# A change to a kernel

A Trainium2 kernel in raw Bass. Each change is traced through the code before it is run; then its result is given, and at the end why.

## The inputs

From the reference program:

~~~python
D_MODEL = 1024
BATCH = 1
SEQ = 256
DEPTH = 1
HEAD_DIM = 64
FOX_HEADS = 8
DIFF_HEADS = 4
FOX_WIDTH = FOX_HEADS * HEAD_DIM
DIFF_WIDTH = DIFF_HEADS * 2 * HEAD_DIM
MIX_WIDTH = FOX_WIDTH + DIFF_WIDTH
IN_WIDTH = 3 * FOX_WIDTH + FOX_HEADS + 3 * DIFF_WIDTH
D_FF = ((8 * D_MODEL // 3 + 255) // 256) * 256
BLOCK_Q = 128
EPS = 1e-6
PLE_DIM = 256
SGU_CHUNK = 128
SGU_GROUPS = 8
SGU_WIDTH = D_MODEL
SGU_GROUP_DIM = SGU_WIDTH // SGU_GROUPS
ATT_HEADS = 16
ATT_WIDTH = ATT_HEADS * HEAD_DIM
MOBA_BLOCK = 256
MOBA_TOPK = 3
Q_CHUNK = 64
REL_BUCKETS = 32
REL_MAX_DIST = 1024
D_FF_2 = 4 * D_MODEL
SPLITS = (SGU_WIDTH, SGU_WIDTH, ATT_WIDTH, ATT_WIDTH, ATT_WIDTH, D_MODEL, D_MODEL)
IN_COLS = sum(SPLITS)
_gather_blocks = jax.vmap(jax.vmap(lambda blocks, idx: blocks[idx]))
_drawn_inputs = setup_inputs
def setup_inputs(seed=0):
    out = dict(first_inputs(seed))
    for name, value in second_inputs(seed + 1).items():
        if name != "x":
            out[name + "_2"] = value
    return out
def setup_inputs(seed=0):
    import zlib
    import numpy as np
    out = dict(_drawn_inputs(seed))
    spreads = {}
    factors = {'ln1_g': 8.0,
     'ln2_g': 8.0,
     'b_f': 8.0,
     'fox_qk_g': 8.0,
     'diff_qk_g': 8.0,
     'diff_lam': 3.128,
     'diff_norm_g': 25.732,
     'ln_v_g_2': 41.912,
     'ln_v_b_2': 64.0,
     'norm_ple_g_2': 200.0,
     'norm_mix_g_2': 8.0,
     'b_sgu_spatial_2': 8.0,
     'rel_bias_2': 27.093,
     'norm_ffn_g_2': 8.0,
     'p_2': 8.0,
     'w_ple_gate_2': 8.0,
     'w_ple_proj_2': 8.0}
    for name, (base, spread) in spreads.items():
        noise = np.random.default_rng([zlib.crc32(name.encode()), seed]).standard_normal(out[name].shape)
        drawn = base * np.exp(spread * noise) if base else spread * noise
        out[name] = __import__('jax').numpy.asarray(drawn.astype(out[name].dtype))
    for name, factor in factors.items():
        out[name] = (out[name] * factor).astype(out[name].dtype)
    return out
~~~

## The kernel

This version passes the check below. Parts that the changes do not touch are left out, as marked.

~~~python
from contextlib import ExitStack
from math import exp as _exp
import numpy as np
import concourse.bass as bass
from concourse import mybir
F32 = mybir.dt.float32
F32R = mybir.dt.float32r
ALU = mybir.AluOpType
ACT = mybir.ActivationFunctionType
AX = mybir.AxisListType.X
P = 128
D = 1024
S = 256
TB = S // P
KC = D // P
HD = 64
FOX, DIFF, MOBA = 8, 4, 16
GATE = HD + FOX
W = 512
DFF = 2816
DFF2 = 4096
EPS = 1e-6
MASKED = -1e30
BUCKETS = 32
LAM_INIT = 0.8 - 0.6 * _exp(0.0)
SKEW = 384
RAW, SPL = 5, 3
STAGE = 19820
C_ID, C_MASK, C_ALIBI, C_HOT = 0, 128, 384, 1408
C_ALL = C_HOT + SKEW
V_LN1, V_B1, V_LN2, V_MIX, V_FFN, V_PLE, V_BS, V_QK, V_DN = 0, 8, 24, 32, 40, 48, 56, 64, 68
V_ALL = 69
V_EARLY = V_LN2
V_C = V_ALL + 3
PAIRS = FOX // 2 + DIFF + MOBA // 2
FOX_P, DIFF_P = FOX // 2, DIFF
BETWEEN = {"fox": (2, 1, 2, 1, 2), 1: (2, 1, 2, 1, 1), 2: (3, 1, 1, 0, 1), 3: (2, 0, 2, 0, 1),
           "diff": (2, 0, 1, 0, 1), 7: (1, 0, 1, 0, 2),
           "moba": (2, 0, 1, 0, 1), 8: (2, 0, 1, 0, 0), 15: (2, 1, 1, 1, 1)}
def kind_of(u):
    return "fox" if u < FOX_P else "diff" if u < FOX_P + DIFF_P else "moba"
def plan():
    tiles, slabs, order = [], [], []
    def tile(name, n, chunks, operand, width=W):
        tiles.append(dict(name=name, n=n, K=chunks, operand=operand, width=width))
        return len(tiles) - 1
    def slab(T, weight, col, k0, chunks=4, width=W):
        s = len(slabs)
        slabs.append(dict(weight=weight, row=k0 * P, chunks=chunks, col=col, cols=width))
        return [("piece", dict(T=T, k=k0 + j, slab=s, off=j * width, first=j == 0, last=j == chunks - 1))
                for j in range(chunks)]
    def whole(name, n, weight, col, operand, width=W):
        T = tile(name, n, KC, operand, width)
        return slab(T, weight, col, 0, 4, width) + slab(T, weight, col, 4, 4, width) + [("evac", T)]
    def long(name, n, weight, operand, chunks):
        T = tile(name, n, chunks, operand)
        out = []
        for k0 in range(0, chunks, 4):
            out += slab(T, weight, n * W, k0, min(4, chunks - k0))
        return out + [("evac", T)]
    def halves(name, weight, col, operand, ahead, between, after=()):
        Ts = [tile(name, n, KC, operand) for n in range(2)]
        out = slab(Ts[0], weight, col, 0) + ahead + slab(Ts[1], weight, col + W, 0) + between
        for n, T in enumerate(Ts):
            out += slab(T, weight, col + n * W, 4) + [("evac", T)] + (after[n] if after else [])
        return out
    def insert(items, *at):
        out = list(items)
        for pos, steps in sorted(at, reverse=True, key=lambda x: x[0]):
            out[pos:pos] = steps
        return out
    def attention(us, filler, late=()):
        filler = list(filler)
        def fill(n):
            out = []
            while n > 0 and filler:
                it = filler.pop(0)
                out.append(it)
                n -= it[0] in ("piece", "ada")
            while filler and filler[0][0] not in ("piece", "ada"):
                out.append(filler.pop(0))
            return out
        out = []
        for u in us:
            moba, c = kind_of(u) == "moba", BETWEEN.get(u, BETWEEN[kind_of(u)])
            if u != us[-1]:
                out += [("scores", u + 1)]
            if moba and u != us[0]:
                out += [("back", u - 1)]
            out += fill(c[0]) + [("probsT", (u, 0))] + fill(c[1])
            if u + 2 <= us[-1]:
                out += [("heads", u + 2)]
            out += fill(c[2])
            if kind_of(u) != "diff":
                out += [("probsT", (u, 1))] + fill(c[3])
            out += [("values", u)] + fill(c[4])
        late = filler + list(late)
        if moba:
            out += late[:3] + [("back", us[-1])]
            late = late[3:]
        return out + late
    def turns(kind, n, pairs):
        return [("turn", (kind, n, h)) for h in pairs]
    def parts(kind, n, pairs):
        return [("part", (kind, n, h)) for h in pairs]
    ada = [("ada", j) for j in range(3 * KC)]
    fox = [tile("fox", n, KC, "h") for n in range(2)]
    def column(j):
        return [("col", j), ("part0", j)]
    def rows(j):
        return [("chunk", j), ("rows", j)]
    early = [("split", None)]
    order += [("cond", 0), ("chunk", 0), ("sums0", 0), ("norm", 0), ("rows", 0), ("early", 0), *early, ("xT", 0), *column(0)]
    order += [*rows(1), ("xT", 1), *early, *column(1)]
    for j in range(KC):
        slabs.append(dict(weight="w_in", row=j * P, chunks=1, col=0, cols=2 * W))
        pair = [("piece", dict(T=fox[n], k=j, slab=j, off=n * W, first=n == 0, last=n == 1)) for n in range(2)]
        if j < KC - 2:
            order += [pair[0], *rows(j + 2), pair[1], ("xT", j + 2), *column(j + 2), *early]
            order += {KC - 4: [("setup", 0)], KC - 3: early + [("relbias", 0)]}.get(j, [])
        elif j == KC - 2:
            order += [pair[0], *early, ("vectors", 0)]
            second = pair[1]
        else:
            order += [pair[0], ("evac", fox[0]), second, pair[1], ("evac", fox[1])]
    order += early + [("fgate", 0), ("unit", 0), ("logf", 0), ("unit", 1)]
    now = whole("fox", 2, "w_in", 2 * W, "h")
    order += insert(now, (4, early), (5, [("cum", 0)]), (6, [("heads", 0)]))
    tail = []
    for n in range(3):
        tail += whole("diff", n, "w_in", 3 * W + FOX + n * W, "h")
    tail = insert(tail, (11, [("unit", 2)]), (20, [("unit", 3)]), (23, ada[8:10]))
    wo = [tile("w_out", n, KC, "mix") for n in range(2)]
    fill = slab(wo[0], "w_out", 0, 0) + slab(wo[1], "w_out", W, 0)
    tail += insert(fill, *[(j, [ada[10 + j]]) for j in range(8)])
    order += [("scores", 0), ("heads", 1), ("lam", 0)] + tail[:3]
    tail = tail[3:]
    order += attention(list(range(FOX_P + DIFF_P)), tail, ada[18:20] + [("grow", 0)])
    order += [("diffnorm", 0)] + ada[20:21] + turns("diff", 0, (0, 1)) + ada[21:22]
    order += slab(wo[0], "w_out", 0, 4) + [("evac", wo[0])]
# ... lines 141 to 146 left out
        now = whole("gate", n, "w_gate", n * W, "h", width) + whole("up", n, "w_up", n * W, "h", width)
# ... lines 148 to 180 left out
        now = whole("ff1", n, "w_ff1_2", n * W, "h")
# ... lines 182 to 207 left out
TILES, SLABS, ORDER, TURNS = plan()
assert [p["slab"] for kind, p in ORDER if kind == "piece" and p["first"]] == list(range(len(SLABS)))
LAST_SLAB = {p["T"]: p["slab"] for kind, p in ORDER if kind == "piece"}
STREAM = [it for it in ORDER if it[0] in ("split", "ada", "chunk")]
STREAM_AT = {it: n for n, it in enumerate(STREAM)}
def transfers(it):
    return 2 if it[0] == "chunk" else 1
def spread(ap, n):
    return bass.AP(tensor=ap.tensor, offset=ap.offset, ap=[list(d) for d in ap.ap] + [[0, n]])
def backwards(ap):
    d = [list(x) for x in ap.ap]
    step, n = d[-1]
    return bass.AP(tensor=ap.tensor, offset=ap.offset + step * (n - 1), ap=d[:-1] + [[-step, n]])
def twice(ap):
    d = [list(d) for d in ap.ap]
    return bass.AP(tensor=ap.tensor, offset=ap.offset, ap=[d[0], [0, TB], d[1]])
def slabs_before(step, operand):
    n = 0
    for it in ORDER:
        if it == step:
            return n
        if it[0] == "piece" and it[1]["last"] and TILES[it[1]["T"]]["operand"] == operand:
            n = it[1]["slab"] + 1
    raise ValueError(step)
def turned_head(u, i):
    k = kind_of(u)
    if k == "fox":
        return 2 * u + i
    if k == "diff":
        return FOX + u - FOX_P
    return FOX + DIFF + 2 * (u - FOX_P - DIFF_P) + i
def pair_of_turned(j):
    if j < FOX:
        return j // 2
    if j < FOX + DIFF:
        return FOX_P + j - FOX
    return FOX_P + DIFF_P + (j - FOX - DIFF) // 2
def build(nc, A, out):
    ctx = ExitStack()
    with ctx:
        def sem(name):
            return ctx.enter_context(nc.semaphore(name))
        def sb(name, shape, dt=F32, where=None):
            return (where or ctx).enter_context(nc.sbuf_tensor(name, shape, dt))
        PS = ctx.enter_context(nc.psum_tensor("PS", [P, 8, W], F32))
        skew = nc.dram_tensor("skew_dram", [MOBA, SKEW], F32, kind="Internal")
# ... lines 254 to 261 left out
        aff1 = sb("aff1", [P, 2, S], F32, gg)
        gg.close()
        alibi = sb("alibi", [P, DIFF, 2 * P], F32, g)
        AB = sb("AB", [P, 4, KC], F32, g)
# ... lines 266 to 280 left out
        vec = sb("vec", [V_ALL, P], F32, gg)
        crow = sb("crow", [KC, P], F32, gg)
        lamb = sb("lamb", [P, 4, HD], F32, gg)
        lprod = sb("lprod", [P, 2, HD], F32, gg)
        cond = sb("cond", [P, 2, KC], F32, gg)
        hot = sb("hot", [BUCKETS + 1, SKEW], F32, gg)
        table = sb("table", [BUCKETS + 1, MOBA], F32, gg)
        relrow = sb("relrow", [MOBA, SKEW], F32, gg)
        gg.close()
        gg = ExitStack()
        _ = sb("setup_space", [P, 1472], F32, gg)
        xn1 = sb("xn1", [P, TB, D], F32, gg)
        gg.close()
        gg = ExitStack()
        _ = sb("relrow_space", [P, 1024], F32, gg)
# ... lines 296 to 335 left out
        _ = sb("stage_space", [P, STAGE])
# ... lines 337 to 342 left out
        con = sb("con", [P, C_ALIBI])
        identr = sb("identr", [P, P], F32R)
        col = sb("col", [P, V_C + KC])
        cond32 = sb("cond32", [P, KC, 32])
        sel = sb("sel", [P, 1])
        lam = sb("lam", [P, 6])
# ... lines 349 to 356 left out
        ident = con[:, C_ID:C_ID + P]
# ... lines 358 to 366 left out
        cond_in = sem("cond_in")
# ... lines 368 to 370 left out
        first_done = sem("first_done")
# ... lines 372 to 375 left out
        rows_ps = sem("rows_ps")
        row_in = sem("row_in")
# ... lines 378 to 380 left out
        aff_made = sem("aff_made")
# ... lines 382 to 388 left out
        vec_ps = sem("vec_ps")
        col_made = sem("col_made")
# ... lines 391 to 393 left out
        rel_ps = sem("rel_ps")
        rel_row = sem("rel_row")
# ... lines 396 to 410 left out
        xn_dve = sem("xn_dve")
# ... lines 412 to 488 left out
        pool_step = sem("pool_step")
        def slab_view(t, slot, s):
            m = SLABS[s]
            return t[:, slot, 0:m["chunks"] * m["cols"]]
        def home(s):
            return (s // 2 % SPL, s % 2) if s < KC else ((s - KC // 2) % SPL, 0)
        def split_view(t, s):
            slot, half = home(s)
            return t[:, slot, half * 2 * W:half * 2 * W + SLABS[s]["chunks"] * SLABS[s]["cols"]]
        def slabs_under(s):
            slot, half = home(s)
            under = [e for e in range(s) if home(e)[0] == slot and (e >= KC or s >= KC or home(e)[1] == half)]
            return under[-1] + 1 if under else 0
        def landed(eng, it):
            n = STREAM_AT[it]
            eng.wait_ge(raw_in[n % RAW], 16 * sum(transfers(STREAM[m]) for m in range(n % RAW, n + 1, RAW)))
            return n % RAW
        def bank0(T):
            return 2 * (T % 2)
        def tile_ps(T):
            return PS[:, bank0(T):bank0(T) + TB, 0:TILES[T]["width"]]
        def complete(eng, T):
            if T == 0:
                eng.wait_ge(first_done, 1)
            else:
                eng.wait_ge(gemm_done, LAST_SLAB[T] + 1)
        def by_rows(T):
            return TILES[T]["name"] in ("w_out", "ple") and TILES[T]["n"] == 1
        def rows_complete(eng, T, t):
            if by_rows(T) and t == 0:
                eng.wait_ge(rows_done, 1 if TILES[T]["name"] == "w_out" else 2)
            else:
                complete(eng, T)
        def tile_readers(T):
            name, n = TILES[T]["name"], TILES[T]["n"]
            if name in ("fox", "diff"):
                j = n + (0 if name == "fox" else 3)
                return [(tok_in, j + 1)] + ([(sq_in, n + 1 + (0 if name == "fox" else 2))] if n < 2 else [])
            if name in ("q", "k", "vatt"):
                return [(tok2_in, 2 * ("q", "k", "vatt").index(name) + n + 1)]
            if name in ("w_out2", "ff2"):
                return [(x_done, 2 * ((4 if name == "w_out2" else 6) + n + 1))]
            if name in ("w_out", "down"):
                return [(scaled, 2 * ((0 if name == "w_out" else 2) + n + 1))]
            s, before = {"gate": (r_in, 0), "up": (hid_in, 0), "v": (v_in, 0), "u": (u_in, 0), "ga": (ga_th, 0),
                         "gb": (gb_in, 0), "ff1": (relu_in, 0), "ple_proj": (pp_in, 0), "ple": (ple_th, 0)}[name]
            return [(s, before + n + 1)]
        def turn_bank(q):
            return 4 + (q % 4 if q >= 2 else q % 2)
        def chunk_bank(j):
            return 6 + j % 2
        def row_of(j):
            return mod[:, 0, j % 2 * 256:(j % 2 + 1) * 256]
        def turn_of(key):
# ... lines 543 to 555 left out
        def is_affine(key):
            return key[0] == "norm" and key[1] == 1
        def affine(key):
            h = 2 * (key[2] % 2)
            return affb[:, h:h + 2, :]
        def gain_of(key, c):
            kind, n, h = key
            if kind == "norm" and n >= 2:
                v = (V_MIX, V_FFN, V_PLE)[n - 2] + 2 * h + c
                return col[:, v:v + 1]
            if kind == "diff":
                return col[:, V_ALL + 2:V_ALL + 3]
            return 0.5 if kind == "merge" else None
        def heads_of(u):
            k = kind_of(u)
            if k == "moba":
                c = (u - FOX_P - DIFF_P) * P
                return tok2[:, 0, :, c:c + P], tok2[:, 1, :, c:c + P], 0.125, 1.0, (tok2_in, 4)
            j = 0 if k == "fox" else 3
            c = (u if k == "fox" else u - FOX_P) * P
            gq, gk = (V_ALL, V_QK + 1) if k == "fox" else (V_ALL + 1, V_QK + 3)
            return (tok1[:, j, :, c:c + P], tok1[:, j + 1, :, c:c + P],
                    col[:, gq:gq + 1], col[:, gk:gk + 1], (qk_ready, 2 if k == "fox" else 4))
        def scores_sb(u):
            return (sc2 if kind_of(u) == "moba" else sc1)[:, u % 2]
        def probs_T(u):
            return pt2 if kind_of(u) == "moba" else pt1
        def heads_bank(u):
            return 7 if kind_of(u) == "moba" else 4
        def probs_bank(u, n):
            return (4, 6)[n] if kind_of(u) == "moba" else 6
        def grow_bank(i):
            return (5, 6)[i]
        def squares_of(n, t, h):
            if n in (3, 4):
                return mod[:, t, :]
            return (None, xnb, xnb, None, None, fin)[n][:, t, h * W:(h + 1) * W]
        NSETUP = 6
        NROWS = 10
        QB = ((0, P), (P, 3 * P))
        block = ctx.enter_context(nc.Block())
        @block.sync
        def _(sp):
            sp.dma_start(crow[:, :], A["c"].rearrange("a (r q) -> (a r) q", q=P)).then_inc(cond_in, 16)
            sp.dma_start(con[:, C_ID:C_ID + P], A["constants"][:, C_ID:C_ID + P]).then_inc(cond_in, 16)
            for n, it in enumerate(STREAM):
                if it == ("chunk", 0):
                    sp.dma_start(x[:, :, :], A["x"][0].rearrange("(t p) d -> p t d", p=P)).then_inc(x_in, 16)
                elif it == ("split", 4):
                    for name, v in (("ln2_g", V_LN2), ("norm_mix_g_2", V_MIX), ("norm_ffn_g_2", V_FFN),
                                    ("norm_ple_g_2", V_PLE)):
                        sp.dma_start(vec[v:v + KC, :], A[name].rearrange("a (r q) -> (a r) q", q=P)).then_inc(vec_in, 16)
                    sp.dma_start(vec[V_BS:V_BS + KC, :], A["b_sgu_spatial_2"][0]).then_inc(vec_in, 16)
                elif it == ("split", 3):
                    for name, r in (("fox_qk_g", V_QK), ("diff_qk_g", V_QK + 2)):
                        for h in range(2):
                            sp.dma_start(vec[r:r + 2, h * HD:(h + 1) * HD], A[name][0]).then_inc(vec_in, 16)
                    sp.dma_start(vec[V_DN:V_DN + 1, :], A["diff_norm_g"]).then_inc(vec_in, 16)
                elif it == ("split", 2):
                    for r in (0, HD):
                        sp.dma_start(wfg[:, :, r:r + FOX], A["w_in"][0, :, 3 * W:3 * W + FOX].rearrange("(c p) h -> p c h", p=P)
                                     ).then_inc(gate_w_in, 16)
                if n >= RAW:
                    kind, i = STREAM[n - RAW]
                    if kind == "ada":
                        sp.wait_ge(ada_used, i - KC + 1)
                    elif kind == "chunk":
                        sp.wait_ge(rows_ps, i + 1)
                    else:
                        sp.wait_ge(lo_made, i + 1)
                if it[0] == "chunk":
                    dst = raw[:, n % RAW, :].rearrange("p (k a c) -> p k a c", k=KC, a=2)
                    for a in range(2):
                        c = a * D + it[1] * P
                        sp.dma_start(dst[:, :, a, :], A["w_ada"][0, :, c:c + P].rearrange("(k p) c -> p k c", p=P)
                                     ).then_inc(raw_in[n % RAW], 16)
                    continue
                if it[0] == "ada":
                    pack, k = divmod(it[1], KC)
                    w, dst = A["w_ada"], raw[:, n % RAW, :]
                    src = w[0, k * P:(k + 1) * P, pack * 4 * W:(pack + 1) * 4 * W]
                else:
                    m = SLABS[it[1]]
                    src = A[m["weight"]][0, m["row"]:m["row"] + m["chunks"] * P,
                                         m["col"]:m["col"] + m["cols"]].rearrange("(c p) n -> p c n", p=P)
                    dst = slab_view(raw, n % RAW, it[1]).rearrange("p (c n) -> p c n", c=m["chunks"])
                sp.dma_start(dst, src).then_inc(raw_in[n % RAW], 16)
            for n in range(2 * TB):
                t, h = divmod(n, 2)
                sp.wait_ge(out_made, n + 1)
                sp.dma_start(out[0, t * P:(t + 1) * P, h * W:(h + 1) * W], fin[:, t, h * W:(h + 1) * W]
                             ).then_inc(out_done, 16)
            sp.wait_ge(out_done, 16 * 2 * TB)
        @block.tensor
        def _(pe):
            reader = {}
            def take(*banks):
                for b in banks:
                    for s, v in reader.pop(b, ()):
                        pe.wait_ge(s, v)
            def products(out_ap, pairs):
                for n, (a, b) in enumerate(pairs):
                    last = pe.matmul(out_ap, a, b, start=(n == 0), stop=(n == len(pairs) - 1))
                return last
            def operand_ready(T, k):
                name = TILES[T]["operand"]
                if name == "mix":
                    if k < 4:
                        pe.wait_ge(mix_lo, k + 1)
                    else:
                        pe.wait_ge(turn_lo, TURNS[("diff", 0, (k - 4) // 2)] + 1)
                elif TILES[T]["name"] in ("fox", "diff"):
                    pe.wait_ge(part_lo, k + 1)
                elif name == "p":
                    pe.wait_ge(p_lo, 1)
                elif name == "hid":
                    kind = "hid" if TILES[T]["K"] == DFF // P else "hid2"
                    pe.wait_ge(turn_lo, TURNS[(kind, k // 4, k % 4 // 2)] + 1)
                else:
                    tn = TILES[T]["name"]
                    key = {"gate": ("norm", 1), "up": ("norm", 1),
                           "w_out2": ("merge",), "ff1": ("norm", 3), "ple": ("norm", 4)}.get(tn, ("norm", 2))
                    key = ("merge", k // 4, k % 4 // 2) if key == ("merge",) else (*key, k // 2)
                    pe.wait_ge(turn_lo, TURNS[key] + 1)
            def operand(T, k, t):
                name = TILES[T]["operand"]
                big = hidT1 if TILES[T]["K"] == DFF // P else hidT2
                src = {"h": hT, "mix": mixT, "p": pT, "hid": big}[name]
                return src[:, 0, k, t * P:(t + 1) * P], src[:, 1, k, t * P:(t + 1) * P]
            for it in ORDER:
                kind, i = it
                if kind == "piece":
                    T, k, s, off = i["T"], i["k"], i["slab"], i["off"]
                    width = TILES[T]["width"]
                    if i["first"]:
                        pe.wait_ge(hi_made, s + 1)
                        pe.wait_ge(lo_made, s + 1)
                    if k == 0 and T >= 2:
                        for ready in tile_readers(T - 2):
                            pe.wait_ge(*ready)
                    operand_ready(T, k)
                    def product(k, off, t):
                        wh = split_view(whi, s)[:, off:off + width]
                        wl = split_view(wlo, s)[:, off:off + width]
                        ah, al = operand(T, k, t)
                        o = PS[:, bank0(T) + t, 0:width]
                        end = k == TILES[T]["K"] - 1
                        pe.matmul(o, ah, wh, start=(k == 0), stop=False)
                        pe.matmul(o, ah, wl, start=False, stop=False)
                        return pe.matmul(o, al, wh, start=False, stop=end)
# ... lines 706 to 718 left out
                        last = product(k, off, t)
                    if i["last"]:
                        last.then_inc(gemm_done, 1)
                    elif (T, k) == (0, KC - 1):
                        last.then_inc(first_done, 1)
                elif kind == "cond":
                    pe.wait_ge(cond_in, 32)
                    pe.transpose(PS[:, 5, 0:KC], crow[:, :], ident[0:KC, 0:KC]).then_inc(c_ps, 1)
                    reader[5] = [(c_col, 1)]
                elif kind == "early":
                    pe.wait_ge(early_in, 32)
                    take(5)
                    pe.transpose(PS[:, 5, 0:V_EARLY], vec[0:V_EARLY, :], ident[0:V_EARLY, 0:V_EARLY]).then_inc(early_ps, 1)
                    reader[5] = [(early_col, 1)]
                elif kind == "rows":
                    if i == 0:
                        pe.wait_ge(cond_made, 1)
                    slot = landed(pe, ("chunk", i))
                    b = 4 + i % 2
                    take(b)
                    for k in range(KC):
                        r = 32 * (k % 4)
                        last = pe.matmul(PS[r:r + 32, b, 0:256], cond32[:, k, :], raw[:, slot, k * 256:(k + 1) * 256],
                                         start=k < 4, stop=k >= 4)
                    last.then_inc(rows_ps, 1)
                    reader[b] = [(row_in, i + 1)]
                elif kind == "xT":
                    b = chunk_bank(i)
                    take(b)
                    pe.wait_ge(xn_act, 1)
                    pe.wait_ge(xn_dve, 1)
                    for t in range(TB):
                        pe.transpose(PS[:, b, t * P:(t + 1) * P], xn1[:, t, i * P:(i + 1) * P], ident)
                    reader[b] = [(aff_made, i + 1)]
                elif kind == "col":
                    pe.wait_ge(row_in, i + 1)
                    if i == 0:
                        pe.wait_ge(sel_made, 1)
                    for a in range(2):
                        last = pe.matmul(PS[:, chunk_bank(i), S + a:S + a + 1], row_of(i)[:, a * P:(a + 1) * P], sel[:, :],
                                         start=True, stop=True)
                    last.then_inc(col_ps, 1)
                elif kind == "vectors":
                    pe.wait_ge(vec_in, 16 * NROWS)
                    take(5)
                    pe.transpose(PS[:, 5, 0:V_ALL], vec[:, :], ident[0:V_ALL, 0:V_ALL]).then_inc(vec_ps, 1)
                    reader[5] = [(col_made, 1)]
                elif kind == "relbias":
                    pe.wait_ge(table_set, 1)
                    pe.wait_ge(setup_in, 16 * NSETUP)
                    take(4)
                    pe.matmul(PS[0:MOBA, 4, 0:SKEW], table[:, :], hot[:, :], start=True, stop=True).then_inc(rel_ps, 1)
                    reader[4] = [(rel_row, 1)]
                elif kind == "ada":
                    pack, k = divmod(i, KC)
                    slot = landed(pe, it)
# ... lines 775 to 948 left out
        @block.scalar
        def _(act):
            own = 0
            act.dma_start(vec[V_LN1:V_LN1 + KC, :], A["ln1_g"].rearrange("a (r q) -> (a r) q", q=P)).then_inc(early_in, 16)
            act.dma_start(vec[V_B1:V_B1 + 2 * KC, :], A["b_ada"][:, 0:2 * D].rearrange("a (r q) -> (a r) q", q=P)
                          ).then_inc(early_in, 16)
            def squares(n, h):
                if n == 1:
                    act.wait_ge(rel_out, 16)
                if n in (3, 4):
                    act.wait_ge(sums_made, 4 * (n - 1) + 2 * h)
                for t in range(TB):
                    act.wait_ge(x_done, 2 * (2 * n - 2 + h) + t + 1)
                    act.activation(squares_of(n, t, h), x[:, t, h * W:(h + 1) * W], ACT.Square,
                                   accum_out=nss[:, n, t, h:h + 1]).then_inc(sums_made, 1)
            for it in ORDER:
                kind, i = it
                if kind == "split":
                    slot = landed(act, it)
                    if slabs_under(i):
                        act.wait_ge(gemm_done, slabs_under(i))
                    act.activation(split_view(whi, i), slab_view(raw, slot, i), ACT.Copy).then_inc(hi_made, 1)
                elif kind == "sums0":
                    act.wait_ge(x_in, 16)
                    act.activation(xn1[:, 0, :], x[:, 0, :], ACT.Square, accum_out=nss[:, 0, 0, 0:1]).then_inc(sums0_made, 1)
                elif kind == "rows":
                    act.wait_ge(rows_ps, i + 1)
                    if i >= 2:
                        act.wait_ge(col_ps, i - 1)
                    act.activation(row_of(i), PS[:, 4 + i % 2, 0:256], ACT.Copy).then_inc(row_in, 1)
                elif kind == "part0":
                    act.wait_ge(aff_made, i + 1)
                    act.activation(hT[:, 0, i, :], aff1[:, i % 2, :], ACT.Copy).then_inc(part_hi, 1)
                elif kind == "cond":
                    act.wait_ge(c_col, 1)
                    act.activation(cond[:, 0, :], col[:, V_C:V_C + KC], ACT.Tanh, scale=0.5).then_inc(cond_th, 1)
                elif kind == "setup":
                    act.wait_ge(zeroed, 1)
                    act.wait_ge(gate_w_in, 32)
                    act.activation(wfgs[:, 0], wfg[:, :, :], ACT.Copy).then_inc(wfg_hi, 1)
                elif kind == "lam":
                    act.wait_ge(lam_dot, 1)
                    act.activation(lam[:, 2:4], lam[:, 0:2], ACT.Exp).then_inc(lam_exp, 1)
                elif kind == "grow":
                    act.wait_ge(g_ps, i + 1)
# ... lines 994 to 998 left out
                elif kind == "norm" and i < 2:
                    act.wait_ge(norm_rs, i + 1)
                    act.activation((xn1, xnb)[i][:, 0, :], x[:, 0, :], ACT.Copy, scale=nrs[:, i, 0:1]).then_inc(xn_act, 1)
                elif kind == "part" or kind == "turn" and not is_affine(i):
                    q = TURNS[i]
# ... lines 1004 to 1008 left out
                    if kind == "part":
                        act.wait_ge(turn_aff, q_affine(i) + 1)
                        act.activation(hi, affine(i), ACT.Copy).then_inc(turn_hi, 1)
                    else:
                        act.wait_ge(turned, q + 1)
                        gain = gain_of(i, 0)
                        if gain is None or isinstance(gain, float):
                            act.activation(hi.rearrange("p c s -> p (c s)"), PS[:, b, :], ACT.Copy,
                                           scale=1.0 if gain is None else gain).then_inc(turn_hi, 1)
                        else:
                            for c in range(2):
# ... lines 1020 to 1086 left out
                elif kind == "evac":
                    T = i
# ... lines 1089 to 1091 left out
                    def rows(out, func, factor, n):
                        act.wait_ge(norm_rs, n + 1)
                        for t in range(TB):
                            last = act.activation(out[:, t, :], PS[:, bank0(T) + t, :], func, scale=factor[:, n, t:t + 1])
                        return last
# ... lines 1097 to 1142 left out
        def _(dve):
            own = [0]
            def then(ins):
                ins.then_inc(dve_step, 1)
                own[0] += 1
                dve.wait_ge(dve_step, own[0])
            def whole(t):
                return t.bitcast(F32)
            dve.memset(table[BUCKETS:BUCKETS + 1, :], MASKED).then_inc(table_set, 1)
            for it in ORDER:
                kind, i = it
                if kind == "split":
# ... lines 1155 to 1158 left out
                    dve.tensor_tensor(split_view(wlo, i), slab_view(raw, slot, i),
                                      whole(split_view(whi, i)), ALU.subtract).then_inc(lo_made, 1)
                elif kind == "cond":
                    dve.wait_ge(c_ps, 1)
                    dve.tensor_copy(col[:, V_C:V_C + KC], PS[:, 5, 0:KC]).then_inc(c_col, 1)
                    dve.tensor_reduce(sel[:, :], ident[:, 0:P:32], AX, ALU.add).then_inc(sel_made, 1)
                    dve.wait_ge(c_col, 1)
                    dve.wait_ge(cond_th, 1)
# ... lines 1167 to 1170 left out
                elif kind == "early":
                    dve.wait_ge(early_ps, 1)
                    dve.tensor_copy(col[:, 0:V_EARLY], PS[:, 5, 0:V_EARLY]).then_inc(early_col, 1)
                    dve.wait_ge(early_col, 1)
                    dve.tensor_scalar(col[:, V_B1 + KC:V_LN2], col[:, V_B1 + KC:V_LN2], 1.0, None, ALU.add
# ... lines 1176 to 1180 left out
                elif kind == "col":
                    b = chunk_bank(i)
                    dve.wait_ge(col_ps, i + 1)
                    dve.wait_ge(ab0_made, 1 + i)
                    dve.tensor_scalar(AB[:, 1, i:i + 1], PS[:, b, S:S + 1], col[:, V_B1 + i:V_B1 + i + 1], None, ALU.add)
                    dve.scalar_tensor_tensor(out=AB[:, 0, i:i + 1], in0=PS[:, b, S + 1:S + 2],
                                             scalar=col[:, V_B1 + KC + i:V_B1 + KC + i + 1],
                                             in1=col[:, V_LN1 + i:V_LN1 + i + 1], op0=ALU.add, op1=ALU.mult
                                             ).then_inc(ab0_made, 1)
                    dve.wait_ge(ab0_made, 2 + i)
                    dve.tensor_scalar(aff1[:, i % 2, :], PS[:, b, 0:S], AB[:, 0, i:i + 1], AB[:, 1, i:i + 1],
                                      ALU.mult, ALU.add).then_inc(aff_made, 1)
                elif kind == "part0":
                    dve.wait_ge(part_hi, i + 1)
                    dve.wait_ge(aff_made, i + 1)
                    dve.tensor_tensor(hT[:, 1, i, :], aff1[:, i % 2, :], whole(hT[:, 0, i, :]), ALU.subtract
                                      ).then_inc(part_lo, 1)
                elif kind == "vectors":
                    dve.wait_ge(vec_ps, 1)
                    then(dve.tensor_copy(col[:, V_LN2:V_ALL], PS[:, 5, V_LN2:V_ALL]))
                    dve.tensor_scalar(col[:, V_ALL:V_ALL + 1], col[:, V_QK:V_QK + 1], HD ** -0.5, None, ALU.mult)
                    dve.tensor_scalar(col[:, V_ALL + 1:V_ALL + 2], col[:, V_QK + 2:V_QK + 3], HD ** -0.5, None, ALU.mult)
                    dve.tensor_scalar(col[:, V_ALL + 2:V_ALL + 3], col[:, V_DN:V_DN + 1], 1.0 - LAM_INIT, None,
                                      ALU.mult).then_inc(col_made, 1)
                elif kind == "setup":
                    dve.wait_ge(cond_in, 32)
                    dve.tensor_copy(identr[:, :], ident)
                    dve.memset(ones[:, :], 1.0)
                    dve.wait_ge(gate_w_in, 32)
                    dve.wait_ge(wfg_hi, 1)
                    dve.tensor_tensor(wfgs[:, 1], wfg[:, :, :], whole(wfgs[:, 0]), ALU.subtract).then_inc(wfg_lo, 1)
                elif kind == "lam":
                    dve.wait_ge(setup_in, 16 * NSETUP)
# ... lines 1214 to 1219 left out
                                             op0=ALU.add, op1=ALU.subtract).then_inc(lam_made, 1)
                elif kind == "relbias":
                    dve.wait_ge(rel_ps, 1)
                    dve.tensor_copy(relrow[:, :], PS[0:MOBA, 4, 0:SKEW]).then_inc(rel_row, 1)
                elif kind == "ada" and i % KC == KC - 1:
                    pack = i // KC
                    dve.wait_ge(ada_used, i - KC + 1)
# ... lines 1227 to 1230 left out
                    def columns(b, j0):
                        return PS[:, b, :].rearrange("p (c j r) -> p j c r", c=4, j=4)[:, j0:j0 + 2, :, 0]
# ... lines 1233 to 1438 left out
                elif kind == "evac":
                    T = i
# ... lines 1441 to 1502 left out
            def then(ins):
                ins.then_inc(pool_step, 1)
                own[0] += 1
                pool.wait_ge(pool_step, own[0])
            def inverse_root(dst, sums, width):
                then(pool.tensor_scalar(dst, sums, 1.0 / width, EPS, ALU.mult, ALU.add))
                n = dst.shape[-1]
                return pool.tensor_tensor(dst, dst, expo[:, 0:n], ALU.pow)
# ... lines 1511 to 1593 left out
def q_affine(key):
    return key[2]
# ... lines 1596 to 1611 left out
_INS = ["x", "c", "ln1_g", "ln2_g", "w_ada", "b_ada", "w_in", "b_f", "fox_qk_g", "diff_qk_g", "diff_lam",
# ... lines 1613 to 1615 left out
def kernel(**inputs):
# ... lines 1617 to 1620 left out
    for name in _INS + ["constants"]:
        a = constants() if name == "constants" else np.ascontiguousarray(inputs[name])
        arrays[f"in_{name}"] = a
        args[name] = nc.dram_tensor(f"in_{name}", a.shape, mybir.dt.from_np(a.dtype), kind="ExternalInput").ap()
    result = nc.dram_tensor("out_x", (1, S, D), F32, kind="ExternalOutput").ap()
# ... lines 1626 to 1629 left out
~~~

## The check

Each version is built for the chip and then run in the instruction-level simulator with its race detector on. The run must end, and the outputs must be finite and agree with the reference within bounds. A version can fail by a data race, a semaphore race, a deadlock, NaN or inf, wrong values, a read of memory that it has not written, or a refusal by the build. The simulator fills memory that was never written with NaN and refuses most reads of bytes that still belong to an earlier tile.

## Change 1, to the kernel above

~~~diff
--- before.py
+++ after.py
@@ -34,8 +34,7 @@
 V_C = V_ALL + 3
 PAIRS = FOX // 2 + DIFF + MOBA // 2
 FOX_P, DIFF_P = FOX // 2, DIFF
-BETWEEN = {"fox": (2, 1, 2, 1, 2), 1: (2, 1, 2, 1, 1), 2: (3, 1, 1, 0, 1), 3: (2, 0, 2, 0, 1),
-           "diff": (2, 0, 1, 0, 1), 7: (1, 0, 1, 0, 2),
+BETWEEN = {"fox": (2, 1, 1, 0, 1), 3: (1, 1, 1, 0, 1), "diff": (1, 0, 1, 0, 1),
            "moba": (2, 0, 1, 0, 1), 8: (2, 0, 1, 0, 0), 15: (2, 1, 1, 1, 1)}
 def kind_of(u):
     return "fox" if u < FOX_P else "diff" if u < FOX_P + DIFF_P else "moba"
@@ -104,37 +103,38 @@
     def parts(kind, n, pairs):
         return [("part", (kind, n, h)) for h in pairs]
     ada = [("ada", j) for j in range(3 * KC)]
-    fox = [tile("fox", n, KC, "h") for n in range(2)]
-    def column(j):
-        return [("col", j), ("part0", j)]
+    fox = [tile("fox", n, KC, "h") for n in range(3)]
     def rows(j):
         return [("chunk", j), ("rows", j)]
     early = [("split", None)]
-    order += [("cond", 0), ("chunk", 0), ("sums0", 0), ("norm", 0), ("rows", 0), ("early", 0), *early, ("xT", 0), *column(0)]
-    order += [*rows(1), ("xT", 1), *early, *column(1)]
+    order += [("cond", 0), ("chunk", 0), ("sums0", 0), ("norm", 0), ("rows", 0), ("early", 0), ("xT", 0), ("col", 0), *early,
+              ("part0", 0)]
     for j in range(KC):
-        slabs.append(dict(weight="w_in", row=j * P, chunks=1, col=0, cols=2 * W))
-        pair = [("piece", dict(T=fox[n], k=j, slab=j, off=n * W, first=n == 0, last=n == 1)) for n in range(2)]
-        if j < KC - 2:
-            order += [pair[0], *rows(j + 2), pair[1], ("xT", j + 2), *column(j + 2), *early]
-            order += {KC - 4: [("setup", 0)], KC - 3: early + [("relbias", 0)]}.get(j, [])
-        elif j == KC - 2:
-            order += [pair[0], *early, ("vectors", 0)]
-            second = pair[1]
+        slabs.append(dict(weight="w_in", row=j * P, chunks=1, col=0, cols=3 * W))
+        step = [("piece", dict(T=fox[n], k=j, slab=j, off=n * W, first=n == 0, last=n == 2)) for n in range(3)]
+        if j < KC - 1:
+            order += rows(j + 1) + step[:1] + [("xT", j + 1), ("col", j + 1), *early, ("part0", j + 1)]
+            if j < KC - 2:
+                order += step[1:]
+                order += [("setup", 0)] if j == KC - 3 else []
+            else:
+                order += [("relbias", 0)]
+                held = step[1:]
         else:
-            order += [pair[0], ("evac", fox[0]), second, pair[1], ("evac", fox[1])]
+            for n in range(3):
+                order += (held[n - 1:n] if n else early + [("vectors", 0)]) + step[n:n + 1] + [("evac", fox[n])]
     order += early + [("fgate", 0), ("unit", 0), ("logf", 0), ("unit", 1)]
-    now = whole("fox", 2, "w_in", 2 * W, "h")
-    order += insert(now, (4, early), (5, [("cum", 0)]), (6, [("heads", 0)]))
     tail = []
     for n in range(3):
         tail += whole("diff", n, "w_in", 3 * W + FOX + n * W, "h")
-    tail = insert(tail, (11, [("unit", 2)]), (20, [("unit", 3)]), (23, ada[8:10]))
+    tail = insert(tail, (4, early), (5, [("cum", 0)]), (6, [("heads", 0)]), (9, early + [("scores", 0), ("heads", 1), ("lam", 0)]),
+                  (11, [("unit", 2)]), (20, [("unit", 3)]), *[(20 + j, [ada[8 + j]]) for j in range(6)])
     wo = [tile("w_out", n, KC, "mix") for n in range(2)]
     fill = slab(wo[0], "w_out", 0, 0) + slab(wo[1], "w_out", W, 0)
-    tail += insert(fill, *[(j, [ada[10 + j]]) for j in range(8)])
-    order += [("scores", 0), ("heads", 1), ("lam", 0)] + tail[:3]
-    tail = tail[3:]
+    tail += insert(fill, *[(2 * j, [ada[14 + j]]) for j in range(4)])
+    ahead = tail.index(("unit", 2))
+    order += tail[:ahead]
+    tail = tail[ahead:]
     order += attention(list(range(FOX_P + DIFF_P)), tail, ada[18:20] + [("grow", 0)])
     order += [("diffnorm", 0)] + ada[20:21] + turns("diff", 0, (0, 1)) + ada[21:22]
     order += slab(wo[0], "w_out", 0, 4) + [("evac", wo[0])]
@@ -491,25 +491,24 @@
             m = SLABS[s]
             return t[:, slot, 0:m["chunks"] * m["cols"]]
         def home(s):
-            return (s // 2 % SPL, s % 2) if s < KC else ((s - KC // 2) % SPL, 0)
+            return s % SPL
         def split_view(t, s):
-            slot, half = home(s)
-            return t[:, slot, half * 2 * W:half * 2 * W + SLABS[s]["chunks"] * SLABS[s]["cols"]]
+            return t[:, home(s), 0:SLABS[s]["chunks"] * SLABS[s]["cols"]]
         def slabs_under(s):
-            slot, half = home(s)
-            under = [e for e in range(s) if home(e)[0] == slot and (e >= KC or s >= KC or home(e)[1] == half)]
-            return under[-1] + 1 if under else 0
+            return max(0, s - SPL + 1)
         def landed(eng, it):
             n = STREAM_AT[it]
             eng.wait_ge(raw_in[n % RAW], 16 * sum(transfers(STREAM[m]) for m in range(n % RAW, n + 1, RAW)))
             return n % RAW
         def bank0(T):
-            return 2 * (T % 2)
+            return 2 * T if T < 3 else 2 * ((T - 3) % 2)
+        def tile_under(T):
+            return T - 3 if T < 5 else T - 2
         def tile_ps(T):
             return PS[:, bank0(T):bank0(T) + TB, 0:TILES[T]["width"]]
         def complete(eng, T):
-            if T == 0:
-                eng.wait_ge(first_done, 1)
+            if T < 2:
+                eng.wait_ge(first_done, T + 1)
             else:
                 eng.wait_ge(gemm_done, LAST_SLAB[T] + 1)
         def by_rows(T):
@@ -596,8 +595,6 @@
         block = ctx.enter_context(nc.Block())
         @block.sync
         def _(sp):
-            sp.dma_start(crow[:, :], A["c"].rearrange("a (r q) -> (a r) q", q=P)).then_inc(cond_in, 16)
-            sp.dma_start(con[:, C_ID:C_ID + P], A["constants"][:, C_ID:C_ID + P]).then_inc(cond_in, 16)
             for n, it in enumerate(STREAM):
                 if it == ("chunk", 0):
                     sp.dma_start(x[:, :, :], A["x"][0].rearrange("(t p) d -> p t d", p=P)).then_inc(x_in, 16)
@@ -690,9 +687,11 @@
                     if i["first"]:
                         pe.wait_ge(hi_made, s + 1)
                         pe.wait_ge(lo_made, s + 1)
-                    if k == 0 and T >= 2:
-                        for ready in tile_readers(T - 2):
+                    if k == 0 and tile_under(T) >= 0:
+                        for ready in tile_readers(tile_under(T)):
                             pe.wait_ge(*ready)
+                    if (T, k) == (2, 0):
+                        take(4, 5)
                     operand_ready(T, k)
                     def product(k, off, t):
                         wh = split_view(whi, s)[:, off:off + width]
@@ -719,8 +718,10 @@
                         last = product(k, off, t)
                     if i["last"]:
                         last.then_inc(gemm_done, 1)
-                    elif (T, k) == (0, KC - 1):
+                    elif T < 2 and k == KC - 1:
                         last.then_inc(first_done, 1)
+                    if (T, k) == (2, KC - 1):
+                        reader[4] = reader[5] = tile_readers(T)
                 elif kind == "cond":
                     pe.wait_ge(cond_in, 32)
                     pe.transpose(PS[:, 5, 0:KC], crow[:, :], ident[0:KC, 0:KC]).then_inc(c_ps, 1)
@@ -734,41 +735,39 @@
                     if i == 0:
                         pe.wait_ge(cond_made, 1)
                     slot = landed(pe, ("chunk", i))
-                    b = 4 + i % 2
+                    b = chunk_bank(i)
                     take(b)
                     for k in range(KC):
                         r = 32 * (k % 4)
                         last = pe.matmul(PS[r:r + 32, b, 0:256], cond32[:, k, :], raw[:, slot, k * 256:(k + 1) * 256],
                                          start=k < 4, stop=k >= 4)
                     last.then_inc(rows_ps, 1)
-                    reader[b] = [(row_in, i + 1)]
                 elif kind == "xT":
                     b = chunk_bank(i)
-                    take(b)
                     pe.wait_ge(xn_act, 1)
                     pe.wait_ge(xn_dve, 1)
                     for t in range(TB):
-                        pe.transpose(PS[:, b, t * P:(t + 1) * P], xn1[:, t, i * P:(i + 1) * P], ident)
-                    reader[b] = [(aff_made, i + 1)]
+                        pe.transpose(PS[:, b, S + t * P:S + (t + 1) * P], xn1[:, t, i * P:(i + 1) * P], ident)
                 elif kind == "col":
                     pe.wait_ge(row_in, i + 1)
                     if i == 0:
                         pe.wait_ge(sel_made, 1)
                     for a in range(2):
-                        last = pe.matmul(PS[:, chunk_bank(i), S + a:S + a + 1], row_of(i)[:, a * P:(a + 1) * P], sel[:, :],
+                        last = pe.matmul(PS[:, chunk_bank(i), a:a + 1], row_of(i)[:, a * P:(a + 1) * P], sel[:, :],
                                          start=True, stop=True)
                     last.then_inc(col_ps, 1)
+                    reader[chunk_bank(i)] = [(aff_made, i + 1)]
                 elif kind == "vectors":
                     pe.wait_ge(vec_in, 16 * NROWS)
-                    take(5)
-                    pe.transpose(PS[:, 5, 0:V_ALL], vec[:, :], ident[0:V_ALL, 0:V_ALL]).then_inc(vec_ps, 1)
-                    reader[5] = [(col_made, 1)]
+                    take(7)
+                    pe.transpose(PS[:, 7, 0:V_ALL], vec[:, :], ident[0:V_ALL, 0:V_ALL]).then_inc(vec_ps, 1)
+                    reader[7] = [(col_made, 1)]
                 elif kind == "relbias":
                     pe.wait_ge(table_set, 1)
                     pe.wait_ge(setup_in, 16 * NSETUP)
-                    take(4)
-                    pe.matmul(PS[0:MOBA, 4, 0:SKEW], table[:, :], hot[:, :], start=True, stop=True).then_inc(rel_ps, 1)
-                    reader[4] = [(rel_row, 1)]
+                    take(6)
+                    pe.matmul(PS[0:MOBA, 6, 0:SKEW], table[:, :], hot[:, :], start=True, stop=True).then_inc(rel_ps, 1)
+                    reader[6] = [(rel_row, 1)]
                 elif kind == "ada":
                     pack, k = divmod(i, KC)
                     slot = landed(pe, it)
@@ -949,6 +948,8 @@
         @block.scalar
         def _(act):
             own = 0
+            act.dma_start(crow[:, :], A["c"].rearrange("a (r q) -> (a r) q", q=P)).then_inc(cond_in, 16)
+            act.dma_start(con[:, C_ID:C_ID + P], A["constants"][:, C_ID:C_ID + P]).then_inc(cond_in, 16)
             act.dma_start(vec[V_LN1:V_LN1 + KC, :], A["ln1_g"].rearrange("a (r q) -> (a r) q", q=P)).then_inc(early_in, 16)
             act.dma_start(vec[V_B1:V_B1 + 2 * KC, :], A["b_ada"][:, 0:2 * D].rearrange("a (r q) -> (a r) q", q=P)
                           ).then_inc(early_in, 16)
@@ -975,7 +976,7 @@
                     act.wait_ge(rows_ps, i + 1)
                     if i >= 2:
                         act.wait_ge(col_ps, i - 1)
-                    act.activation(row_of(i), PS[:, 4 + i % 2, 0:256], ACT.Copy).then_inc(row_in, 1)
+                    act.activation(row_of(i), PS[:, chunk_bank(i), 0:256], ACT.Copy).then_inc(row_in, 1)
                 elif kind == "part0":
                     act.wait_ge(aff_made, i + 1)
                     act.activation(hT[:, 0, i, :], aff1[:, i % 2, :], ACT.Copy).then_inc(part_hi, 1)
@@ -1182,13 +1183,13 @@
                     b = chunk_bank(i)
                     dve.wait_ge(col_ps, i + 1)
                     dve.wait_ge(ab0_made, 1 + i)
-                    dve.tensor_scalar(AB[:, 1, i:i + 1], PS[:, b, S:S + 1], col[:, V_B1 + i:V_B1 + i + 1], None, ALU.add)
-                    dve.scalar_tensor_tensor(out=AB[:, 0, i:i + 1], in0=PS[:, b, S + 1:S + 2],
+                    dve.tensor_scalar(AB[:, 1, i:i + 1], PS[:, b, 0:1], col[:, V_B1 + i:V_B1 + i + 1], None, ALU.add)
+                    dve.scalar_tensor_tensor(out=AB[:, 0, i:i + 1], in0=PS[:, b, 1:2],
                                              scalar=col[:, V_B1 + KC + i:V_B1 + KC + i + 1],
                                              in1=col[:, V_LN1 + i:V_LN1 + i + 1], op0=ALU.add, op1=ALU.mult
                                              ).then_inc(ab0_made, 1)
                     dve.wait_ge(ab0_made, 2 + i)
-                    dve.tensor_scalar(aff1[:, i % 2, :], PS[:, b, 0:S], AB[:, 0, i:i + 1], AB[:, 1, i:i + 1],
+                    dve.tensor_scalar(aff1[:, i % 2, :], PS[:, b, S:2 * S], AB[:, 0, i:i + 1], AB[:, 1, i:i + 1],
                                       ALU.mult, ALU.add).then_inc(aff_made, 1)
                 elif kind == "part0":
                     dve.wait_ge(part_hi, i + 1)
@@ -1197,7 +1198,7 @@
                                       ).then_inc(part_lo, 1)
                 elif kind == "vectors":
                     dve.wait_ge(vec_ps, 1)
-                    then(dve.tensor_copy(col[:, V_LN2:V_ALL], PS[:, 5, V_LN2:V_ALL]))
+                    then(dve.tensor_copy(col[:, V_LN2:V_ALL], PS[:, 7, V_LN2:V_ALL]))
                     dve.tensor_scalar(col[:, V_ALL:V_ALL + 1], col[:, V_QK:V_QK + 1], HD ** -0.5, None, ALU.mult)
                     dve.tensor_scalar(col[:, V_ALL + 1:V_ALL + 2], col[:, V_QK + 2:V_QK + 3], HD ** -0.5, None, ALU.mult)
                     dve.tensor_scalar(col[:, V_ALL + 2:V_ALL + 3], col[:, V_DN:V_DN + 1], 1.0 - LAM_INIT, None,
@@ -1220,7 +1221,7 @@
                                              op0=ALU.add, op1=ALU.subtract).then_inc(lam_made, 1)
                 elif kind == "relbias":
                     dve.wait_ge(rel_ps, 1)
-                    dve.tensor_copy(relrow[:, :], PS[0:MOBA, 4, 0:SKEW]).then_inc(rel_row, 1)
+                    dve.tensor_copy(relrow[:, :], PS[0:MOBA, 6, 0:SKEW]).then_inc(rel_row, 1)
                 elif kind == "ada" and i % KC == KC - 1:
                     pack = i // KC
                     dve.wait_ge(ada_used, i - KC + 1)
~~~

### Trace

1. Hunks in order.
- `BETWEEN`: new filler counts for the fox and diff pairs.
- `plan`: three fox tiles over slabs of `3 * W` columns; the early steps are reordered; `cum`, `heads 0`, `scores 0`, `heads 1`, `lam` and `ada[10:14]` move into the diff tail.
- `home`, `split_view`, `slabs_under`: one slab per slot, `s % SPL`.
- `bank0`, `tile_under`, `complete`: tile 2 takes banks 4 and 5; `first_done` counts to 2.
- The `crow` and `con` loads leave the sync queue.
- PE piece: waits on `tile_under(T)`, `take(4, 5)`, readers of banks 4 and 5.
- PE `rows`, `xT`, `col` all use `chunk_bank(i)` (6 or 7); `vectors` moves to bank 7, `relbias` to bank 6.
- ScalarE: issues the two `cond_in` loads; its `rows` copy reads `chunk_bank(i)`.
- VectorE: `col`, `vectors`, `relbias` read the new banks and columns.

2. Chunk bank, trip i = 0, b = 6. The order is `("rows", 0), ("early", 0), ("xT", 0), ("col", 0)`.
- PE `rows 0` writes `PS[r:r + 32, 6, 0:256]` for r = 0, 32, 64, 96 and increments `rows_ps` to 1.
- ScalarE waits `rows_ps >= 1`, reads `PS[:, 6, 0:256]` on all 128 partitions, then increments `row_in` to 1.
- PE `early` waits `early_in >= 32` and `take(5)`, which pops `(c_col, 1)`. Neither follows the ScalarE copy: `early_in` comes from loads issued at the head of the ScalarE stream.
- PE `xT 0` waits only `xn_act >= 1` and `xn_dve >= 1`, then writes `PS[:, 6, 256:384]` and `PS[:, 6, 384:512]`.
Does either wait place the transposes after the ScalarE read? `xn_act` is incremented in `("norm", 0)`, which stands before `("rows", 0)` in the ScalarE stream, so it says nothing about the later copy. The increment of `xn_dve` is in lines left out. The diff removed `take(b)` from `xT` and removed `reader[b] = [(row_in, i + 1)]` from `rows`. The first wait on `row_in` is in `col`, after the transposes.

3. Trip i = 1, b = 7, removes any dependence on the unseen `xn_dve`, since both `xn` waits are already met. The PE stream is `rows 1`, piece (T = 0, k = 0), `xT 1`, `col 1`. The piece waits `hi_made >= 1`, `lo_made >= 1`, `part_lo >= 1`. The ScalarE stream is `split 0`, `part0 0`, `rows 1`, `split 1`. `hi_made` = 1 comes from `split 0`; `part_lo` = 1 follows `part_hi` = 1 from `part0 0`. Both stand before the `rows 1` copy, so none of the three waits covers it. `xT 1` then writes `PS[:, 7, 256:512]` while the read of `PS[:, 7, 0:256]` may still be running.

4. Middle and last trips. For j = 3 the stream is `rows 4` (bank 6), piece (0, 3) waiting on values 4 of `hi_made`, `lo_made`, `part_lo`, then `xT 4`. Those values come from `split 3` and `part0 3`, which precede the `rows 4` copy. For j = 6: `rows 7` (bank 7), piece (0, 6), `xT 7`, in the same pattern. Every trip has a TensorE write and a ScalarE read in one bank with no semaphore between them.

5. Do disjoint columns make this safe? The read covers bytes 0 to 1023 of each partition's bank and the write bytes 1024 to 2047, both over all four quadrants. The Trainium skill, "PSUM — Partial Sum Buffer", states that two engines on the same bank and quadrant collide even at different addresses, and that guarding must go by bank and quadrant. Before the change `rows` used banks 4 and 5 and `xT` used 6 and 7, so the pair never met. The change creates an unordered PSUM bank conflict, first at `xT 0` or at the latest `xT 1`.

6. The other chunk-bank accesses.
- `col i` writes columns 0 and 1 after `pe.wait_ge(row_in, i + 1)`, so it follows the ScalarE read.
- VectorE reads `0:1`, `1:2` and `S:2 * S` after `col_ps >= i + 1`; matmuls complete in program order, so the transposes are done.
- `rows i+2` does `take(b)` on `(aff_made, i + 1)`, set in `col`. Closed.
- `start=True` in `col` clears bits only, and the transposed data in 256:512 stays. The accumulation of `rows` (k = 0..3 start, 4..7 add, one quadrant each) ends before these writes.

7. Banks 4 and 5 for tile 2. At (2, 0) `take(4, 5)` pops `(early_col, 1)` for bank 5; bank 4 has had no user. `tile_under` gives -3, -2, -1 for T = 0, 1, 2 (no wait), 0 for T = 3 (banks 0, 1), 1 for T = 4 (banks 2, 3), 3 for T = 5 (banks 0, 1). These match `bank0`. After (2, 7) both readers hold `(tok_in, 3)`, and `take` accepts the list form. The later users of banks 4 and 5, such as `heads` and `cum`, are left out.

8. `relbias` in bank 6: the last `col` there is i = 6, so `take(6)` waits `aff_made >= 7`. `vectors` in bank 7: `take(7)` waits `aff_made >= 8`, set by `col 7`. `table[:, :]`, `hot` and `vec` keep their waits. Both are ordered.

9. Split slots. A fox slab is 1536 columns, below the 2048 of a four-chunk slab. Slab 3 reuses slot 0 and waits `gemm_done >= 1`. In the stream, `split 3` is at j = 2, and the last piece of slab 0 is at j = 0. `split 7` (j = 6) needs `gemm_done >= 5`, given at j = 4. `split 8` (j = 7) needs 6, given at j = 5. `split 9`, after the loop, needs 7, given by `held[1]`. Each producer is earlier in `ORDER`, so no cycle forms. The lines that number the `early` splits are left out.

10. Last trip, j = 7: piece (0, 7) increments `first_done` to 1, piece (1, 7) to 2, matching `complete` for T = 0 and 1. `held` = (1, 6), (2, 6); (2, 6) carries `last` for slab 6 and (2, 7) for slab 7, so `gemm_done` rises in slab order and `complete(2)` waits 8. The `first` pieces remain in slab order for the assert.

11. Moved loads. ScalarE may issue these plain copies as SP did; `cond_in` still receives 2 × 16 = 32, and PE `cond` and VectorE `setup` wait for 32. No reader is left uncovered.

12. Filler. The tail after `("unit", 2)` holds 14 diff pieces, 6 + 4 `ada` steps and 8 `w_out` pieces, 32 in all. The counts are 5 + 5 + 5 + 4 for fox and 4 × 3 for diff, 31; the remainder goes out through `late`. The deciding waits of `scores`, `heads` and `values` are left out.

13. Weighing. No build refusal and no deadlock appears in the printed lines. The fault of steps 2 to 5 lacks an ordering on every schedule and arises in the opening chunk steps, ahead of anything in the attention part. The forecast is a PSUM bank conflict between the `xT` transposes and the ScalarE copy `act.activation(row_of(i), PS[:, chunk_bank(i), 0:256], ACT.Copy)`.

Verdict before the run: it fails with a data race (chance of passing: 6 in 100).

### Result

The version failed with a data race.

~~~text
PsumBankConflict: PSUM bank conflict (core 0): PE WRITE(PS) and the earlier Activation READ(PS) both use PSUM bank 6, partitions 0-31, and nothing orders them: the earlier instruction is Activation instruction #8 and engine PE is only synchronized with Activation instructions through #7.
Prior Instruction I-5345 : ACT Activation wait:S[rows_ps]>=1 out=[dt.float32@mod_set:[[1536, 128], [1, 256]]] in=[dt.float32@PS_set+3072:[[4096, 128], [1, 256]], 0, 1, 0] func=ActivationFunctionType.Copy  update:S[row_in]++1
Current Instruction I-392 :  PE Matmult wait:S[xn_dve]>=1 out=[dt.float32@PS_set+3328:[[4096, 128], [1, 128]]] in=[dt.float32@con_set:[[384, 128], [1, 128]], dt.float32@xn1_set:[[2048, 128], [1, 128]]] start_tensor_calc=True stop_tensor_calc=True is_transpose=True tile_size=(128, 128) tile_position=(0, 0) 
~~~

## Trying a fix

Step 2 found it. PE is ordered through Activation #7, while #8 is the copy at `PS_set+3072`, bank 6; the transpose starts at `PS_set+3328`, column 256. Dropping `take(b)` set it off. Each `xT i` must wait for `row_in` to reach `i + 1`.

~~~diff
--- before.py
+++ after.py
@@ -745,4 +745,5 @@
                 elif kind == "xT":
                     b = chunk_bank(i)
+                    pe.wait_ge(row_in, i + 1)
                     pe.wait_ge(xn_act, 1)
                     pe.wait_ge(xn_dve, 1)
~~~

ScalarE increments `row_in` to `i + 1` on completing the copy of trip i, so every transpose in banks 6 and 7 now follows that read. The copy needs only `rows i` and columns up to `i - 2`, all earlier in `ORDER`, so no cycle forms. No space or count changes. The remaining risk is a second fault in the left-out users of banks 4 and 5, the reordered attention filler or the shifted tile banks, which the first stop hid. Chance of passing: 72 in 100.

The patched version passed the check.

The patched version passed the simulator's check; it was not run on a chip. The patch cures the fault and gives up any overlap of `xT i` with the ScalarE copy. "Dropping `take(b)` set it off" is incomplete: the change also moved `rows` into the bank of `xT`, and without `reader[b] = [(row_in, i + 1)]` in `rows`, also removed, `take(b)` would pop nothing. Restoring both is another place to mend. The wait in `col` is now redundant. The forecast's risks rested on left-out lines.

## Why change 1 failed

The deciding rule comes from the Trainium skill, "PSUM — Partial Sum Buffer": two engines must not use one bank and quadrant at once, even at disjoint columns. Before the change `rows` used banks 4 and 5 and `xT` banks 6 and 7, so `xT` needed no wait on the copy.

By the same page, an overlap on a chip raises `PSUM_COLLISION` and can give the reader wrong data; whether these two overlap in time there is not run.

The trace in hindsight. Steps 2 and 5 decided it, and both hold.

The message settles the doubt of step 2: `xn_dve`, whose increment is left out, does not order the pair, so the conflict comes at `xT 0` in bank 6, not first at `xT 1`. The trace named no second fault. Steps 7, 9 and 12 rested partly on left-out lines (later users of banks 4 and 5, split numbering, attention waits); the patched version keeps those parts unchanged and passes in the simulator, which settles nothing about the chip.

To carry over. When a change packs two PSUM regions into one bank, check that any two accesses by different engines to one bank and quadrant are ordered, by a direct wait or through a chain of waits, even where the columns are disjoint. A wait that stands one step later in the TensorE stream does not cover the write before it.
